# A change to a kernel

A Trainium2 kernel in raw Bass. Each change is traced through the code before it is run; then its result is given, and at the end why.

## The inputs

From the reference program:

~~~python
D_MODEL = 1024
BATCH = 1
SEQ = 512
DEPTH = 1
DEC_BATCH = 1
DEC_SEQ = 64
PAST_LEN = 128
CHUNK = 64
Q_BLOCK = 128
ROPE_THETA = 500000.0
EPS = 1e-6
H_A = 8
Q_LORA = 384
KV_LORA = 256
QK_NOPE = 64
QK_ROPE = 32
V_A = 128
MLA_SCALE = 1.0 / math.sqrt(QK_NOPE + QK_ROPE)
H_B = 8
D_B = 64
V_B = 2 * D_B
ROT_B = D_B // 4
DIFF_SCALE = 1.0 / math.sqrt(D_B)
N_GROUPS = 4
EXP_PER_GROUP = 8
N_EXPERTS = N_GROUPS * EXP_PER_GROUP
TOP_K_IN_GROUP = 2
D_EXPERT = 256
D_PLE = 256
IN_SIZES = (Q_LORA, KV_LORA, QK_ROPE, H_B * 2 * D_B, H_B * 2 * D_B, H_B * V_B, D_MODEL, D_MODEL)
IN_COLS = sum(IN_SIZES)
IN_OFFSETS = tuple(sum(IN_SIZES[:i + 1]) for i in range(len(IN_SIZES) - 1))
kernel_name = 'hybrid_mla_diffattn_hmoe_stream_step'
~~~

The reference program's inputs, by name, type and shape:

~~~text
x_prompt: float32 [1, 512, 1024]
x_sample: float32 [1, 64, 1024]
p_prompt: float32 [1, 1, 512, 256]
p_sample: float32 [1, 1, 64, 256]
cache_mla_ckv: float32 [1, 1, 128, 256]
cache_mla_krope: float32 [1, 1, 128, 32]
cache_diff_k: float32 [1, 1, 128, 8, 2, 64]
cache_diff_v: float32 [1, 1, 128, 8, 128]
g_mix: float32 [1, 1024]
w_in: float32 [1, 1024, 5792]
g_q_lat: float32 [1, 384]
w_uq: float32 [1, 384, 768]
g_kv_lat: float32 [1, 256]
w_uk: float32 [1, 256, 512]
w_uv: float32 [1, 256, 1024]
g_mla_qn: float32 [1, 64]
g_mla_qr: float32 [1, 32]
g_mla_kn: float32 [1, 64]
g_mla_kr: float32 [1, 32]
g_diff_q: float32 [1, 64]
g_diff_k: float32 [1, 64]
lambda_q1: float32 [1, 64]
lambda_k1: float32 [1, 64]
lambda_q2: float32 [1, 64]
lambda_k2: float32 [1, 64]
g_diff_sub: float32 [1, 128]
w_out: float32 [1, 1024, 1024]
g_ffn: float32 [1, 1024]
w_router_grp: float32 [1, 1024, 4]
b_router_grp: float32 [1, 4]
w_router_exp: float32 [1, 1024, 32]
b_router_exp: float32 [1, 32]
w_exp_in: float32 [1, 32, 1024, 512]
w_exp_out: float32 [1, 32, 256, 1024]
g_ple: float32 [1, 1024]
w_ple_gate: float32 [1, 1024, 1024]
w_ple_proj: float32 [1, 256, 1024]
~~~

## The kernel

This version passes the check below. Parts that the changes do not touch are left out, as marked.

~~~python
import math
from contextlib import ExitStack
import numpy as np
import concourse.bass as bass
from concourse import mybir
F32 = mybir.dt.float32
F32R = mybir.dt.float32r
I32 = mybir.dt.int32
U32 = mybir.dt.uint32
ACT = mybir.ActivationFunctionType
ALU = mybir.AluOpType
AX = mybir.AxisListType
P = 128
D = 1024
# ... lines 15 to 17 left out
TILES = PT + 1
# ... lines 19 to 24 left out
H = 8
QL, KVL, NOPE, RD = 384, 256, 64, 32
# ... lines 27 to 44 left out
class Item:
    def __init__(self, name, kind, src, col, width, kt, tiles, lhs, split, half=0):
        self.name, self.kind, self.src, self.col, self.width = name, kind, src, col, width
        self.kt, self.tiles, self.lhs, self.split, self.half = kt, tiles, lhs, split, half
def plan():
# ... lines 50 to 55 left out
    first = [Item("q_lat", "norm", "w_in", columns["q_lat"], QL, 8, TILES, "act", True),
# ... lines 57 to 63 left out
    latent = [Item("uk", "norm", "w_uk", 0, 512, 2, TILES + 1, "ckv", False), uv[0], uq[0], uv[1], uq[1]]
# ... lines 65 to 67 left out
    return first, latent, out, ple
def number(keys):
    return {k: i for i, k in enumerate(keys)}
def trunk(nc, a, o):
    first, latent, outp, ple = plan()
    phases = [first, latent, outp, ple]
    items = [c for ph in phases for c in ph]
    start = {id(ph): sum(len(x) for x in phases[:i]) for i, ph in enumerate(phases)}
    units = number([(i, t) for i, c in enumerate(items) for t in range(c.tiles)])
    granules = number([(i, g) for i, c in enumerate(items) if c.split for g in range(c.kt // 2)])
    normed = number([(i, t) for i, c in enumerate(items) if c.kind == "norm" for t in range(c.tiles)])
    normitems = number([i for i, c in enumerate(items) if c.kind == "norm"])
    RAW, RING = 3, 2
    QZ = 3
    RSUM = 6
# ... lines 83 to 88 stand in the diff
        c = items[i]
        return 2 if c.name == "uk" else 1 if c.kind == "norm" else 0
    tgroups = [("x", t, s) for t in range(TILES) for s in range(2)]
# ... lines 92 to 101 stand in the diff
    tg = number(tgroups)
    with ExitStack() as ctx:
        def sb(name, shape, dt=F32, c=ctx):
            return c.enter_context(nc.sbuf_tensor(name, shape, dt))
        def sem(name):
            return ctx.enter_context(nc.semaphore(name))
        def dram(name, shape, dt=F32):
            return nc.dram_tensor(name, shape, dt, kind="Internal").ap()
        acc = ctx.enter_context(nc.psum_tensor("acc", [P, 6, 512], F32))
        tp = ctx.enter_context(nc.psum_tensor("tp", [P, 2, 512], F32))
        va_rows = dram("va_rows", [TOK + P, D])
        hn_rows = dram("hn_rows", [REAL, D])
        y_rows = dram("y_rows", [NASSIGN, D])
        pj_rows = dram("pj_rows", [TOK, D])
        ident = sb("ident", [P, P])
# ... lines 117 to 128 left out
        gates = sb("gates", [P, TILES, 2 * D], c=early)
# ... lines 130 to 132 left out
        qT = sb("qT", [P, H, SEQ + DEC], c=early)
        kT = sb("kT", [P, H, KEYS], c=early)
# ... lines 135 to 178 left out
        before = sb("before", [P, P], c=route)
# ... lines 180 to 211 left out
        zeroed = sem("zeroed")
# ... lines 213 to 215 left out
        t_done, t_copied, hi_copied, pt_copied = sem("t_done"), sem("t_copied"), sem("hi_copied"), sem("pt_copied")
# ... lines 217 to 224 left out
        o_done = {p: sem(f"o_done_{p}") for p in "ba"}
        comb_done = {p: sem(f"comb_done_{p}") for p in "ba"}
        sqo_done, ro_done = sem("sqo_done"), sem("ro_done")
        merged_done = sem("merged_done")
        sub_done = sem("sub_done")
        ld_h = sem("ld_h")
        dve_own, act_own, pool_own = sem("dve_own"), sem("act_own"), sem("pool_own")
        copied = number([k for k in tgroups if k[0] not in ("attn_b", "attn_a", "hn")])
        pt = number([k for k in tgroups if k[0] in ("attn_b", "attn_a")])
        def wait_group_copied(eng, key):
            if key in copied:
                eng.wait_ge(t_copied, copied[key] + 1)
# ... lines 237 to 240 left out
        def wait_bank_for(eng, key):
            if tg[key] >= 2:
                wait_group_copied(eng, tgroups[tg[key] - 2])
        def dmas_of(i):
            return {"ckv": 2, "dk": 1, "dv": 1, "uv": 1}.get(items[i].name, 0)
        def out_count(i, t):
            return sum(dmas_of(n) for n in range(i + 1) if items[n].tiles > t)
# ... lines 248 to 257 left out
        def kas(t):
            flat = [pr, prT, qz][max(t - 3, 0)][:, :, :, :].rearrange("p a b c -> p (a b c)")
            at = t * H * HD if t < 4 else 0
            return flat[:, at:at + H * HD]
        def wait_slot_free(eng, i, t):
            before = [n for n in range(i) if uses_zs(n) and items[n].tiles > t]
            if not before:
                return
            n = before[-1]
            c = items[n]
            if c.kind == "norm" and c.name != "uk":
                eng.wait_ge(t_done, tg[(n, t, subs(n) - 1)] + 1)
            if c.name == "uk":
                eng.wait_ge(y_done, y_index[(n, t)] + 1)
            if c.kind in ("residual", "ple"):
                eng.wait_ge(y_done, y_index[(n, t)] + 1)
            if c.name == "proj":
                eng.wait_ge(pj_sent[t], 16)
            if out_count(n, t):
                eng.wait_ge(outz[t], 16 * out_count(n, t))
# ... lines 278 to 287 stand in the diff
            return 2 if ph == "b" else 4
        def probs(ph, n, c):
            return pr[:, n % 3, c, :] if ph == "b" else pr[:, n % 3, (n // 3) % 2, :]
        def prob_slots(ph):
            return 3 if ph == "b" else 6
        def y_norm_of_phase(ph):
            return sum(c.tiles for x in phases[:phases.index(ph) + 1] for c in x if c.kind == "norm")
        hi_index = number([k for k in tgroups if k[0] in ("x", "merged", "pe", "hp")])
        y_index = number([(i, t) for i, c in enumerate(items) if c.kind in ("norm", "residual", "ple")
                          for t in range(c.tiles)])
        def groups(i):
            return {"q_lat": [(0, 1, QL, QL, 1.0)],
                    "ckv": [(0, 1, KVL, KVL, 1.0), (KVL, 1, RD, RD, 1.0)],
                    "dq": [(0, 8, DB, DB, DIFF_SCALE ** 2)],
                    "dk": [(0, 8, DB, DB, 1.0)],
# ... lines 303 to 311 left out
        def wait_ring_free(eng, n):
# ... lines 313 to 317 left out
            else:
                eng.wait_ge(z_done, units[(i, items[i].tiles - 1)] + 1)
# ... lines 320 to 625 left out
        def late_vector(dve, link, halve_lo, split_lo, run):
# ... lines 627 to 633 left out
            link(dve.tensor_tensor(R["le"], lgt[:, :, NG:NG + NE],
                                   b_r[:, NG:NG + NE].unsqueeze(1).broadcast_to([P, TILES, NE]), ALU.add))
            link(dve.tensor_tensor(R["lg"][:, :, 0:NG], lgt[:, :, 0:NG],
                                   b_r[:, 0:NG].unsqueeze(1).broadcast_to([P, TILES, NG]), ALU.add))
# ... lines 638 to 648 left out
            link(dve.tensor_scalar(R["pen"], R["pen"], -1.0, BIG, ALU.add, ALU.mult))
            le3 = R["le"].rearrange("p t (g e) -> p (t g) e", e=EPG)
            link(dve.tensor_tensor(le3, le3, R["pen"].rearrange("p t g -> p (t g)").unsqueeze(2).broadcast_to(
                [P, TILES * NG, EPG]), ALU.add))
# ... lines 653 to 671 left out
            dve.tensor_tensor(R["hot"][:, 0:TILES, :], R["hot1"][:, 0, :, :], R["hot1"][:, 1, :, :], ALU.add).then_inc(hot_done, 1)
            dve.wait_ge(grp_exp, 1)
            link(dve.tensor_reduce(R["gsum"], R["e_grp"], AX.X, ALU.add))
            link(dve.reciprocal(R["gsum"], R["gsum"]))
            dve.wait_ge(exp2_out, 1)
            link(dve.tensor_scalar(R["d2"], R["e2"], 1.0, None, ALU.add))
# ... lines 678 to 685 left out
            link(dve.tensor_reduce(R["cnt"], R["more"], AX.X, ALU.add))
            link(dve.tensor_tensor_scan(R["cum"], ones[:, 0:NE], R["cnt"], 0.0, ALU.mult, ALU.add))
            link(dve.tensor_tensor(R["startof"], R["cum"], R["cnt"], ALU.subtract))
            link(dve.tensor_scalar(R["startof"], R["startof"], float(NE - 1), None, ALU.add))
# ... lines 690 to 692 left out
            link(dve.tensor_tensor(R["later"], R["later"], io_e.unsqueeze(1).broadcast_to([P, TILES, NE]), ALU.add))
            link(dve.scalar_tensor_tensor(R["slotbase"], R["later"], float(SLOTS), ranks[:, 0:TILES, :], ALU.mult,
                                          ALU.add))
# ... lines 696 to 698 left out
            for j in range(2):
                ins = dve.tensor_reduce(R["slot"][:, j * TILES:j * TILES + TILES], R["hot1"][:, j, :, :], AX.X,
                                        ALU.add)
            link(ins)
            for j in range(2):
                ins = dve.tensor_tensor(R["slot"][:, j * TILES:j * TILES + TILES],
                                        R["slot"][:, j * TILES:j * TILES + TILES], token[:, :, 2], ALU.add)
# ... lines 706 to 710 left out
            link(dve.tensor_reduce(R["nge"], R["ge"], AX.X, ALU.add))
            link(dve.scalar_tensor_tensor(R["slot"], R["nge"], -float(P), R["slot"], ALU.mult, ALU.add))
            link(dve.tensor_scalar(R["slot"], R["slot"], float(P), None, ALU.add))
            dve.tensor_tensor(R["in_block"], R["slot"].unsqueeze(2).broadcast_to([P, n2, P]),
                              io128.unsqueeze(1).broadcast_to([P, n2, P]), ALU.is_equal)
            for j in range(2):
# ... lines 717 to 720 left out
                dve.scalar_tensor_tensor(what[:, :, PAIRS:2 * PAIRS], ohb, float(REAL * j), what[:, :, 0:PAIRS],
                                         ALU.mult, ALU.add)
# ... lines 723 to 729 left out
            link(dve.tensor_reduce(R["ge"][:, 0, 0:more], cmp_, AX.X, ALU.add))
# ... lines 731 to 733 left out
            dve.tensor_scalar(n_blocks[:, 0:1], R["cum"][0:1, NE - 1:NE], float(NE), None, ALU.add)
            dve.wait_ge(plan_done, 1)
            pl3 = acc[:, 0, 0:3 * PAIRS].rearrange("p (a b) -> p a b", b=PAIRS)
            dve.tensor_scalar(R["pl"][:, 0, :], pl3[:, 0, :], -1.0, 0.0, ALU.add, ALU.max)
            link(dve.tensor_scalar(R["pl"][:, 1, :], pl3[:, 1, :], 0.0, 4.0 * NASSIGN, ALU.is_equal, ALU.mult))
            link(dve.tensor_tensor(R["pl"][:, 1, :], pl3[:, 1, :], R["pl"][:, 1, :], ALU.add))
            link(dve.tensor_scalar(R["pl"][:, 1, :], R["pl"][:, 1, :], -1.0, None, ALU.add))
# ... lines 741 to 794 left out
            for t in range(TILES + 2):
                if t < TILES:
                    rows = ROWS[t]
                    if t == 0:
                        dve.wait_ge(ld_y[0], 16)
                        link(dve.tensor_tensor(h[0:rows, t, :], h[0:rows, t, :], ysum[0:rows, t, 1, :], ALU.add))
                    else:
                        dve.wait_ge(y_summed, t)
                    dve.tensor_tensor(h[0:rows, t, :], h[0:rows, t, :], ysum[0:rows, t % 3, 0, :],
                                      ALU.add).then_inc(y_added, 1)
# ... lines 805 to 816 left out
        def late_gpsimd(pool, link, inverse_rms):
            pool.memset(ones[:, :], 1.0).then_inc(ones_set, 1)
            for t in range(TILES):
                pool.wait_ge(h_sq, TILES + t + 1)
                link(pool.tensor_tensor(sum_h[:, t:t + 1], ss_h[:, 2 * t:2 * t + 1], ss_h[:, 2 * t + 1:2 * t + 2],
                                        ALU.add))
# ... lines 823 to 864 left out
            for t in range(TILES + 1):
                if t < TILES:
# ... lines 867 to 870 left out
                    pool.tensor_tensor(ysum[0:rows, t % 3, 0, :], ysum[0:rows, t % 3, 0, :],
                                       ysum[0:rows, t % 3, 1, :], ALU.add).then_inc(y_summed, 1)
# ... lines 873 to 883 left out
        last_first = len(first) - 1
# ... lines 885 to 893 left out
        def _(sp):
            for t in range(TILES):
                sp.dma_start(gates[0:ROWS[t], t, 0:D], a["x"][t * P:t * P + ROWS[t], :]).then_inc(ld_x[t], 16)
# ... lines 897 to 909 left out
            for j, name in enumerate(("lambda_q1", "lambda_k1", "lambda_q2", "lambda_k2")):
                sp.dma_start(zs[:, 5, 64 * j:64 * j + 64], a[name].partition_broadcast(P)).then_inc(ld_const, 16)
            sp.dma_start(gates[:, 0, D:2 * D], a["cache_k"]).then_inc(ld_const, 16)
            sp.dma_start(gates[:, 1, D:D + KVL], a["cache_ckv"]).then_inc(ld_const, 16)
            sp.dma_start(krope[:, CACHE, :], a["cache_krope"]).then_inc(ld_const, 16)
            every = [(i, g) for i in range(len(first)) for g in range(items[i].kt // 2)][2:]
            for n, (i, g) in enumerate(every):
# ... lines 917 to 924 left out
            first_dv = next(i for i, c in enumerate(first) if c.name == "dv")
            for hd in range(H):
# ... lines 927 to 929 left out
                if hd % (H // 2) == 0:
# ... lines 931 to 939 left out
                sp.wait_ge(outz[t], 16 * out_count(last_latent, t))
            o_first = start[id(outp)]
            rest = [(i, g) for i in phase_items(outp) for g in range(items[i].kt // 2)]
            for hd in range(H):
                cols = slice(hd * VB, hd * VB + VB)
                if hd >= 2:
                    sp.wait_ge(pv_done["a"], TILES * (hd - 1))
                else:
                    sp.wait_ge(pv_done["b"], TILES * H)
                sp.dma_start(vh[:, hd % 2, :, :],
                             va_rows.rearrange("(t p) n -> p t n", p=P)[:, :, cols]).then_inc(ld_v[hd % 2], 16)
                if hd == 1:
                    for i, g in rest[:RAW]:
                        load_granule(sp, i, g)
            sp.wait_ge(s_done["a"], H * TILES)
            for t in range(TILES):
                sp.dma_start(ptok[0:ROWS[t], t, :], a["p"][t * P:t * P + ROWS[t], :]).then_inc(ld_p, 16)
            sp.wait_ge(t_copied, copied[("merged", TILES - 1, 1)] + 1)
            for t in range(TILES):
                sp.dma_start(h[0:ROWS[t], t, :], a["x"][t * P:t * P + ROWS[t], :]).then_inc(ld_h, 16)
            for i, g in rest[RAW:]:
                load_granule(sp, i, g)
            late_sync(sp)
        def key_tiles(t):
            if t < PT:
                return [(j, P, j * P) for j in range(t + 1)]
            return [(CACHE, PAST, SEQ), (PT, DEC, SEQ + PAST)]
        @block.tensor
        def _(pe):
            pe.wait_ge(ld_start, 32)
            def turn(key, blocks, rows=P, cols=P, pitch=P):
                wait_bank_for(pe, key)
                bank = tg[key] % 2
                for j, src in enumerate(blocks):
                    last = pe.transpose(tp[0:cols, bank, j * P:j * P + rows], src, ident[0:rows, 0:rows])
                last.then_inc(t_done, 1)
            def multiply(i, between):
                c = items[i]
                lo_name = {"act": {0: "x", 2: "merged", 3: "hp"}.get(
                    next(n for n, ph in enumerate(phases) if c in ph)), "pe": "pe"}.get(c.lhs)
                steps = c.kt // 2 if c.split else 1
                for g in range(steps):
                    if c.split:
                        pe.wait_ge(lo_done, granules[(i, g)] + 1)
                    for t in range(c.tiles):
                        bank = acc[:, t, 0:c.width]
                        rows = slice(t * P, t * P + P)
                        if g == 0:
                            if lo_name:
                                wait_group_copied(pe, (lo_name, t, 0 if lo_name == "pe" else 1))
                            before = [n for n in range(i) if items[n].tiles > t]
# ... lines 991 to 1012 left out
            def transposes(i, tiles=range(TILES + 1)):
                c = items[i]
                if c.kind != "norm":
                    return
                for t in tiles:
                    if t >= c.tiles:
                        continue
                    pe.wait_ge(y_done, y_index[(i, t)] + 1)
                    z = zs[:, t, :]
                    if c.name == "uq":
                        turn((i, t, 0), [z[:, j * HD:j * HD + HD] for j in range(4)], cols=HD)
                    elif c.name == "uk":
                        for s in range(2):
                            turn((i, t, s), [kas(t)[:, j * HD:j * HD + HD] for j in range(4 * s, 4 * s + 4)], cols=HD)
                    else:
                        n = {"q_lat": 3, "ckv": 2}.get(c.name, 4)
                        turn((i, t, 0), [z[:, j * P:j * P + P] for j in range(n)])
            def turn_cache():
                pe.wait_ge(ld_const, 16 * NCONST)
                for s in range(2):
                    turn(("cache_k", 0, s), [gates[:, 0, D + j * P:D + j * P + P] for j in range(4 * s, 4 * s + 4)])
                turn(("cache_ckv", 0, 0), [gates[:, 1, D + j * P:D + j * P + P] for j in range(2)])
            def run(ph):
                ids = phase_items(ph)
                for i in ids:
                    def between(g):
                        if i - 2 in ids and deferred(i - 2):
                            if items[i].split:
                                transposes(i - 2, DEFERRED[g])
                            else:
                                transposes(i - 2)
                    multiply(i, between)
                    if i == 0:
# ... lines 1046 to 1056 stand in the diff
                        pe.wait_ge(exp_done[ph], maps * (n + 1 - bank_uses(ph)))
                    if ph == "b":
                        pe.wait_ge(qz_done, n + 1)
                    for c in range(maps):
                        bank = score_bank(ph, n, c)
                        lhs = qz[:, n % QZ, c, 0:ROWS[t]] if ph == "b" else qT[:, hd, t * P:t * P + ROWS[t]]
                        mm = pe.matmul(acc[0:ROWS[t], bank, 0:nk], lhs, kT[:, hd, k0:k0 + nk],
                                       start=True, stop=(t == PT))
                        if t < PT:
                            mm = pe.matmul(acc[:, bank, nk - CHUNK:nk], mask[:, 0:P], mask[:, P:P + CHUNK],
                                           start=False, stop=True)
                    mm.then_inc(s_done[ph], 1)
                def turn_probs(n):
                    hd, t = unit(n)
                    if ph == "b":
# ... lines 1072 to 1077 left out
                    for j, (_, nk, _) in enumerate(key_tiles(t)):
# ... lines 1079 to 1082 left out
                def values(n):
                    hd, t = unit(n)
                    pe.wait_ge(pt_copied, pt[(name, n, 0)] + 1)
                    if n % TILES == 0:
                        pe.wait_ge(ld_v[hd % 2], 48 * (hd // 2 + 1) if ph == "b" else 48 * 4 + 16 * (hd // 2 + 1))
                    if n >= 2:
                        pe.wait_ge(o_done[ph], n - 1)
                        if ph == "b":
                            pe.wait_ge(sqo_done, n - 1)
                    kt_ = key_tiles(t)
                    for j, (slot, nk, _) in enumerate(kt_):
                        mm = pe.matmul(acc[0:ROWS[t], 4 + n % 2, 0:VB], prT[0:nk, n % 2, j, 0:ROWS[t]],
                                       vh[0:nk, hd % 2, slot, :], start=(j == 0), stop=(j == len(kt_) - 1))
                    mm.then_inc(pv_done[ph], 1)
                n_units = H * TILES
                lag = LAG[ph]
                for n in range(n_units + lag + 1):
                    if n < n_units:
# ... lines 1101 to 1106 stand in the diff
                pe.wait_ge(xn_done, t + 1)
                for s in range(2):
                    turn(("x", t, s), [gates[:, t, j * P:j * P + P] for j in range(4 * s, 4 * s + 4)])
            run(first)
            pe.wait_ge(z_copied, units[(last_first, TILES - 1)] + 1)
            pe.wait_ge(t_copied, copied[(last_norm(first), TILES - 1, 0)] + 1)
            attention("b", 2)
            pe.wait_ge(exp_done["b"], 2 * H * TILES)
            pe.wait_ge(o_done["b"], H * TILES)
            pe.wait_ge(sqo_done, H * TILES)
# ... lines 1117 to 1129 stand in the diff
            pe.wait_ge(zeroed, 3)
            for t in range(TILES):
                turn(("pe", t, 0), [ptok[:, t, j * P:j * P + P] for j in range(2)])
            run(outp)
            late_tensor(pe, turn, run)
        @block.scalar
        def _(act):
            own = [0]
            def link(ins):
                own[0] += 1
                ins.then_inc(act_own, 1)
                act.wait_ge(act_own, own[0])
            def split_hi(i, g):
                c, n = items[i], granules[(i, g)]
                act.wait_ge(ld_raw[n % RAW], 16 * (n // RAW + 1))
# ... lines 1145 to 1147 left out
            def copy_out(i, tiles=range(TILES + 1)):
                c = items[i]
                for t in tiles:
                    if t >= c.tiles:
# ... lines 1152 to 1161 left out
                    elif c.kind == "gate":
                        at = (0 if c.name == "ga" else D) + 512 * c.half
                        act.activation(gates[:, t, at:at + 512], src, ACT.Sigmoid).then_inc(z_copied, 1)
                    else:
                        act.activation(embed_tile(1, t), src, ACT.Copy).then_inc(z_copied, 1)
            def squares(i):
# ... lines 1168 to 1170 left out
                for t in range(c.tiles):
# ... lines 1172 to 1182 left out
            def run(ph, halved=0):
                ids = list(phase_items(ph))
                for i in ids + [ids[-1] + 1]:
                    steps = items[i].kt // 2 if i in ids and items[i].split else 0
                    done = halved if i == ids[0] else 0
                    if steps > 0 >= done:
                        split_hi(i, 0)
                    if i - 1 == residual_last and i - 1 in ids:
# ... lines 1191 to 1195 left out
                    if i - 1 in ids:
# ... lines 1197 to 1199 left out
                    if i - 1 in ids:
# ... lines 1201 to 1203 left out
                    if i - 1 == start[id(outp)] and i in ids:
                        act.wait_ge(ss_done, y_norm_of_phase(latent))
# ... lines 1206 to 1212 left out
            for t in range(TILES):
# ... lines 1214 to 1218 left out
                act.activation(zs[:, 0:2, :].rearrange("p a b -> p (a b)"), gates[:, t, 0:D], ACT.Square,
# ... lines 1220 to 1225 left out
            run(first)
            def attention(ph, maps):
                name = "attn_" + ph
                n_units = H * TILES
                def exps(n):
                    hd, t = unit(n)
# ... lines 1232 to 1240 left out
                def copy_turned(n):
                    hd, t = unit(n)
                    rows, bank = ROWS[t], tg[(name, n, 0)] % 2
                    act.wait_ge(t_done, tg[(name, n, 0)] + 1)
                    if n >= 2:
                        act.wait_ge(pv_done[ph], n - 1)
                    if t < PT:
                        act.activation(prT[:, n % 2, 0:t + 1, :],
                                       tp[:, bank, 0:(t + 1) * P].rearrange("p (k r) -> p k r", r=P),
                                       ACT.Copy).then_inc(pt_copied, 1)
                    else:
                        act.activation(prT[:, n % 2, 0, 0:rows], tp[:, bank, 0:rows], ACT.Copy)
                        act.activation(prT[0:DEC, n % 2, 1, 0:rows], tp[0:DEC, bank, P:P + rows],
                                       ACT.Copy).then_inc(pt_copied, 1)
                def square_out(n):
                    hd, t = unit(n)
# ... lines 1257 to 1260 left out
                    act.activation(sq[0:rows, 0:VB], acc[0:rows, 4 + n % 2, 0:VB], ACT.Square,
                                   accum_out=ss_o[0:rows, t * H + hd:t * H + hd + 1]).then_inc(sqo_done, 1)
                lag = LAG[ph]
                for n in range(n_units + lag + 1):
                    if lag <= n < n_units + lag:
                        copy_turned(n - lag)
                    if n > lag and ph == "b":
                        square_out(n - lag - 1)
                    if n < n_units:
                        exps(n)
            act.wait_ge(ss_done, y_norm_of_phase(first))
            attention("b", 2)
            act.wait_ge(sqo_done, H * TILES)
            act.wait_ge(t_done, tg[("attn_b", H * TILES - 1, 0)] + 1)
# ... lines 1275 to 1281 stand in the diff
                halve_hi("pe", 0, t, 2, phi)
            run(outp)
            late_scalar(act, link, halve_hi, split_hi, run)
        @block.vector
        def _(dve):
            own = [0]
            def link(ins):
                own[0] += 1
                ins.then_inc(dve_own, 1)
                dve.wait_ge(dve_own, own[0])
            def split_lo(i, g):
                c, n = items[i], granules[(i, g)]
                dve.wait_ge(hi_done, n + 1)
                dve.tensor_tensor(wlo[:, n % RING, :, 0:c.width], raw[:, n % RAW, :, 0:c.width],
                                  whi[:, n % RING, :, 0:c.width].bitcast(F32), ALU.subtract).then_inc(lo_done, 1)
            def halve_lo(name, s, t, n, hi, lo):
                dve.wait_ge(hi_copied, hi_index[(name, t, s)] + 1)
                cols = (slice(4 * s, 4 * s + n), slice(t * P, t * P + P))
                dve.tensor_tensor(lo[:, cols[0], cols[1]],
                                  tp[:, tg[(name, t, s)] % 2, 0:n * P].rearrange("p (k r) -> p k r", r=P),
                                  hi[:, cols[0], cols[1]].bitcast(F32), ALU.subtract).then_inc(t_copied, 1)
            def copy_group(key, dst, rows, n, width):
                dve.wait_ge(t_done, tg[key] + 1)
                src = tp[0:rows, tg[key] % 2, 0:n * P].rearrange("p (k r) -> p k r", r=P)[:, :, 0:width]
                dve.tensor_copy(dst, src).then_inc(t_copied, 1)
            def copy_turned(i, tiles=range(TILES + 1)):
                c = items[i]
                if c.kind != "norm":
                    return
                for t in tiles:
                    if t >= c.tiles:
                        continue
                    q = slice(t * P, t * P + ROWS[t]) if t < TILES else None
                    k = slice(KCOL[t], KCOL[t] + (ROWS[t] if t < TILES else P))
                    hs = slice(4 * c.half, 4 * c.half + 4)
                    if c.name == "q_lat":
                        copy_group((i, t, 0), q_latT[:, :, t * P:t * P + P], P, 3, P)
                    elif c.name == "ckv":
                        copy_group((i, t, 0), ckvT[:, :, t * P:t * P + P], P, 2, P)
                    elif c.name == "dq":
                        copy_group((i, t, 0), qT[:, hs, q], P, 4, ROWS[t])
                    elif c.name == "dk":
                        copy_group((i, t, 0), kT[:, hs, k], P, 4, ROWS[t])
                    elif c.name == "uq":
                        copy_group((i, t, 0), qT[0:HD, hs, q], HD, 4, ROWS[t])
                    else:
                        for s in range(2):
                            copy_group((i, t, s), kT[0:HD, 4 * s:4 * s + 4, k], HD, 4, ROWS[t] if t < TILES else P)
            def sums_of(i):
# ... lines 1331 to 1336 left out
                if m >= 2:
                    old = list(normitems)[m - 2]
                    dve.wait_ge(rstd_done, y_norm[(old, items[old].tiles - 1)] + 1)
                for t in range(c.tiles):
                    dve.wait_ge(sq_done, y_norm[(i, t)] + 1)
                    at = t * total
                    for n, g in enumerate(gs):
                        ins = dve.tensor_reduce(ss_z[m % 2][:, at:at + g[1]], grouped(sq[:, :], g), AX.X, ALU.add)
                        at += g[1]
                    ins.then_inc(ss_done, 1)
            def rotate(t, z, n, half):
# ... lines 1348 to 1354 left out
                return dve.tensor_tensor(z, r[0], r[1], ALU.add)
            def normalise(i, tiles):
                c = items[i]
                if c.kind != "norm":
                    return
                gs = groups(i)
                total = sum(g[1] for g in gs)
                m = normitems[i]
                for t in tiles:
                    dve.wait_ge(rstd_done, y_norm[(i, t)] + 1)
                    z = zs[:, t, :]
                    r = r_z[m % 2][:, t * total:t * total + total]
                    if c.name in ("q_lat", "ckv"):
                        gain = {"q_lat": gq_lat, "ckv": gkv}[c.name]
                        for n, (off, _, size, _, _) in enumerate(gs):
                            ins = dve.scalar_tensor_tensor(z[:, off:off + size], z[:, off:off + size], r[:, n:n + 1],
                                                           gain[:, off:off + size], ALU.mult, ALU.mult)
                        if c.name == "ckv":
                            link(ins)
                            link(rotate(t, z[:, KVL:KVL + RD].unsqueeze(1), 1, RD // 2))
                            ins = dve.tensor_copy(krope[:, t, :], z[:, KVL:KVL + RD])
                        ins.then_inc(y_done, 1)
                        continue
                    names = {"dq": ["diff_q"], "dk": ["diff_k"], "uq": ["mla_qn", "mla_qr"], "uk": ["mla_kn"]}[c.name]
                    at = 0
                    for g, nm in zip(gs, names):
                        ins = dve.tensor_tensor(grouped(z, g), grouped(z, g),
                                                r[:, at:at + g[1]].unsqueeze(2).broadcast_to([P, g[1], g[2]]), ALU.mult)
                        at += g[1]
                    link(ins)
                    if c.name == "uk":
                        keys = kas(t).rearrange("p (h s) -> p h s", s=HD)
                    for g, nm in zip(gs, names):
                        dst = grouped(z, g) if c.name != "uk" else keys[:, :, 0:NOPE]
                        ins = dve.tensor_tensor(dst, grouped(z, g),
                                                gvec[:, gv[nm], 0:g[2]].unsqueeze(1).broadcast_to([P, g[1], g[2]]),
                                                ALU.mult)
                    if c.name == "uk":
                        ins = dve.tensor_copy(keys[:, :, NOPE:HD],
                                              krope[:, t, :].unsqueeze(1).broadcast_to([P, H, RD]))
                    elif c.name == "uq":
                        link(ins)
                        ins = rotate(t, grouped(z, gs[1]), 4, RD // 2)
                    else:
                        link(ins)
                        ins = rotate(t, z.rearrange("p (n s) -> p n s", s=DB)[:, :, 0:ROT], 8, ROT // 2)
                    ins.then_inc(y_done, 1)
            def add_residual(i, t):
# ... lines 1403 to 1407 left out
                dve.tensor_tensor(hh, hh, zs[:, t, :], ALU.add).then_inc(y_done, 1)
# ... lines 1409 to 1417 left out
            def finish(i, tiles):
                c = items[i]
                normalise(i, tiles)
                if c.kind == "residual" and i != residual_last:
                    for t in tiles:
                        add_residual(i, t)
                if c.kind == "ple":
                    for t in tiles:
                        cols = slice(512 * c.half, 512 * c.half + 512)
                        dve.wait_ge(z_copied, units[(i, t)] + 1)
                        link(dve.tensor_tensor(pj[:, t, cols], pj[:, t, cols], zs[:, t, :], ALU.mult))
                        dve.tensor_tensor(h[:, t, cols], h[:, t, cols], pj[:, t, cols], ALU.add).then_inc(y_done, 1)
            def run(ph, halved=0):
                ids = list(phase_items(ph))
                for i in ids + [ids[-1] + 1, ids[-1] + 2]:
# ... lines 1433 to 1446 stand in the diff
                    if spread:
                        copy_turned(i - 2, DEFERRED[0])
                    if i - 1 in ids:
                        sums_of(i - 1)
                    if steps > 2:
                        split_lo(i, 2)
                    if spread:
                        copy_turned(i - 2, DEFERRED[1])
                    if n:
                        finish(i - 1, range(0, n // 2 + 1))
                    if steps > 3:
                        split_lo(i, 3)
                    if spread:
                        copy_turned(i - 2, DEFERRED[2])
# ... lines 1461 to 1464 left out
            for t in range(TILES + 1):
                if t < TILES:
                    dve.wait_ge(x_rstd, t + 1)
                    dve.scalar_tensor_tensor(gates[:, t, 0:D], gates[:, t, 0:D], r_x[:, t:t + 1], grow[:, :],
# ... lines 1469 to 1471 left out
                        halve_lo("x", s, t - 1, 4, lhi, llo)
            dve.wait_ge(ld_const, 16 * NCONST)
            lq = zs[:, 5, :]
            for j in range(2):
                dve.tensor_tensor_reduce(rot[:, j, 0:64], lq[:, 128 * j:128 * j + 64], lq[:, 128 * j + 64:128 * j + 128],
                                         1.0, 0.0, ALU.mult, ALU.add, lamv[:, j:j + 1]).then_inc(lam_dots, 1)
            def first_extras():
                for s in range(2):
                    copy_group(("cache_k", 0, s), kT[:, 4 * s:4 * s + 4, SEQ:SEQ + PAST], P, 4, P)
                copy_group(("cache_ckv", 0, 0), ckvT[:, :, TOK:TOK + P], P, 2, P)
                dve.wait_ge(lam_exp, 1)
                link(dve.tensor_tensor(lamv[:, 4:5], lamv[:, 3:4], lamv[:, 2:3], ALU.subtract))
                dve.tensor_scalar(pair[:, 1:2], lamv[:, 4:5], -LAM_INIT, None, ALU.add)
                dve.tensor_scalar(pair[:, 0:1], lamv[:, 4:5], 0.0, 1.0, ALU.mult, ALU.add)
# ... lines 1486 to 1491 stand in the diff
                    hd, t = unit(n)
                    rows, nk, b = ROWS[t], sum(r for _, r, _ in key_tiles(t)), score_bank(ph, n, 0)
                    dve.wait_ge(s_done[ph], n + 1)
                    if n >= bank_uses(ph):
                        dve.wait_ge(exp_done[ph], maps * (n + 1 - bank_uses(ph)))
                    dve.tensor_reduce(negmax[0:rows, b:b + maps], acc[0:rows, b:b + maps, 0:nk], AX.X, ALU.max,
                                      negate=True).then_inc(nm_done[ph], 1)
                def combine(n):
                    hd, t = unit(n)
                    rows, nk, b = ROWS[t], sum(r for _, r, _ in key_tiles(t)), score_bank(ph, n, 0)
                    q = 2 * (n % RSUM)
                    dve.wait_ge(exp_done[ph], maps * (n + 1))
                    rr = rsum[0:rows, q:q + maps]
                    ins = dve.reciprocal(rr, sums[0:rows, b:b + maps])
                    if ph == "a":
                        ins.then_inc(comb_done[ph], 1)
                        return
                    link(ins)
                    link(dve.tensor_tensor(rr, rr, pair[0:rows, :], ALU.mult))
                    p0, p1 = probs(ph, n, 0)[0:rows, 0:nk], probs(ph, n, 1)[0:rows, 0:nk]
# ... lines 1512 to 1517 stand in the diff
                    dve.wait_ge(pv_done[ph], n + 1)
                    out = acc[0:rows, 4 + n % 2, 0:VB]
                    if ph == "b":
                        dve.wait_ge(sqo_done, n + 1)
                        g = gates[0:rows, t, D + hd * VB:D + hd * VB + VB]
                        dve.tensor_tensor(g, out, g, ALU.mult).then_inc(o_done[ph], 1)
                    else:
                        g = gates[0:rows, t, hd * VB:hd * VB + VB]
                        dve.wait_ge(comb_done[ph], n + 1)
                        dve.scalar_tensor_tensor(g, out, rsum[0:rows, 2 * (n % RSUM):2 * (n % RSUM) + 1], g, ALU.mult,
                                                 ALU.mult).then_inc(o_done[ph], 1)
                lag = LAG[ph]
                for n in range(n_units + lag + 1):
                    if n < n_units:
                        maxima(n)
                    if 1 <= n <= n_units:
# ... lines 1534 to 1548 stand in the diff
                halve_lo("pe", 0, t, 2, phi, plo)
            run(outp)
            late_vector(dve, link, halve_lo, split_lo, run)
        @block.gpsimd
        def _(pool):
            own = [0]
            def link(ins):
                own[0] += 1
                ins.then_inc(pool_own, 1)
                pool.wait_ge(pool_own, own[0])
            def inverse_rms(dst, src, n, size, eps_scale=1.0):
                f = eps_scale
                link(pool.tensor_scalar(src, src, 1.0 / (size * f), EPS / f, ALU.mult, ALU.add))
                return pool.tensor_tensor(dst, src, neghalf[:, 0:n], ALU.pow)
            link(pool.memset(small[:, :], 0.0))
            link(pool.memset(neghalf[:, :], -0.5))
            link(pool.memset(qz[:, :, :, :], 0.0))
            pool.memset(gates[DEC:P, PT, 0:D], 0.0).then_inc(zeroed, 1)
# ... lines 1567 to 1571 left out
            def factors(i):
                c, gs, m = items[i], groups(i), normitems[i]
                total = sum(g[1] for g in gs)
                if m >= 2:
                    before = list(normitems)[m - 2]
                    pool.wait_ge(y_done, y_index[(before, items[before].tiles - 1)] + 1)
                for t in range(c.tiles):
                    pool.wait_ge(ss_done, y_norm[(i, t)] + 1)
                    at = t * total
                    for off, k, size, _, f in gs:
                        part_ = ss_z[m % 2][:, at:at + k]
                        link(pool.tensor_scalar(part_, part_, 1.0 / (size * f), EPS / f, ALU.mult, ALU.add))
# ... lines 1584 to 1588 left out
            def send(i):
# ... lines 1590 to 1592 left out
                for t in range(c.tiles):
# ... lines 1594 to 1608 left out
            for i in phase_items(first):
# ... lines 1610 to 1612 left out
            pool.wait_ge(t_copied, copied[(last_norm(first), TILES - 1, 0)] + 1)
            for n in range(H * TILES):
                hd, t = unit(n)
# ... lines 1616 to 1621 left out
            pool.wait_ge(sqo_done, H * TILES)
            pool.memset(qT[HD:P, :, :], 0.0).then_inc(q_zeroed, 1)
            pool.wait_ge(q_zeroed, 1)
            for i in phase_items(latent):
                if items[i].kind == "norm":
                    factors(i)
                send(i)
            inverse_rms(r_o, ss_o, H * TILES, VB).then_inc(ro_done, 1)
            pool.wait_ge(ro_done, 1)
            pool.wait_ge(o_done["b"], H * TILES)
            for t in range(TILES):
                heads = gates[:, t, D:2 * D].rearrange("p (h v) -> p h v", v=VB)
                link(pool.tensor_tensor(heads, heads, r_o[:, t * H:t * H + H].unsqueeze(2).broadcast_to([P, H, VB]),
                                        ALU.mult))
                pool.tensor_tensor(heads, heads, gvec[:, gv["diff_sub"], :].unsqueeze(1).broadcast_to([P, H, VB]),
                                   ALU.mult).then_inc(sub_done, 1)
                pool.wait_ge(sub_done, t + 1)
            pool.wait_ge(s_done["a"], H * TILES)
            pool.memset(ptok[DEC:P, PT, :], 0.0).then_inc(zeroed, 1)
            pool.wait_ge(zeroed, 2)
            pool.wait_ge(t_copied, copied[("merged", TILES - 1, 1)] + 1)
            pool.memset(h[DEC:P, PT, :], 0.0).then_inc(zeroed, 1)
            pool.wait_ge(zeroed, 3)
            late_gpsimd(pool, link, inverse_rms)
def constants():
    pos = np.concatenate([np.arange(SEQ), PAST + np.arange(DEC), np.zeros(TOK - SEQ - DEC)]).astype(np.float32)
    parts = []
    for r in (RD, ROT):
        half = r // 2
        inv = np.float32(ROPE_THETA) ** (-np.arange(half, dtype=np.float32) * np.float32(2.0 / r))
        ang = pos[:, None] * inv[None, :]
        c, s = np.cos(ang), np.sin(ang)
        parts += [c, c, -s, s]
    iota = np.zeros((1, 320), np.float32)
    iota[0, 0:P] = np.arange(P)
    iota[0, P:P + 32] = P * np.arange(32)
    iota[0, 160:192] = SLOTS * np.arange(32)
    iota[0, 192:192 + NE] = np.arange(NE)
# ... lines 1660 to 1669 left out
def kernel(**inputs):
# ... lines 1671 to 1674 left out
    arrays = {
# ... lines 1676 to 1679 left out
        "w_in": flat("w_in", D, -1), "w_uq": flat("w_uq", QL, H * HD), "w_uk": flat("w_uk", KVL, H * NOPE),
# ... lines 1681 to 1700 left out
    for who, n in (("p", SEQ), ("s", DEC)):
        res += [g["ckv_" + who].reshape(1, 1, n, KVL), g["kr_" + who].reshape(1, 1, n, RD),
                g["dk_" + who].reshape(1, 1, n, H, 2, DB), g["dv_" + who].reshape(1, 1, n, H, VB)]
    return tuple(res)
~~~

## The check

Each version is built for the chip and then run in the instruction-level simulator with its race detector on. The run must end, and the outputs must be finite and agree with the reference within bounds. A version can fail by a data race, a semaphore race, a deadlock, NaN or inf, wrong values, a read of memory that it has not written, or a refusal by the build. The simulator fills memory that was never written with NaN and refuses most reads of bytes that still belong to an earlier tile.

## Change 1, to the kernel above

~~~diff
--- before.py
+++ after.py
@@ -83,6 +83,10 @@
     DEFERRED = [range(0, 2), range(2, 4), range(4, TILES), range(0)]
     EG, ERING = 12, 6
     PAIRS = (NBLK + 1) // 2
+    TILE_ORDER = [0, 3, 4, 2, 1]
+    LAG = {"b": 3, "a": 4}
+    NORM_AT = {2 * t + 1: t for t in range(TILES)}
+    TURN_AT = {2 * t + 4: t for t in range(TILES)}
     LATE_SLOT = 8
     EARLY = 2
     def subs(i):
@@ -92,10 +96,12 @@
     tgroups += [("cache_k", 0, 0), ("cache_k", 0, 1), ("cache_ckv", 0, 0)]
     tgroups += [(i, t, s) for i in range(len(first)) for t in range(items[i].tiles) for s in range(subs(i))]
     tgroups += [("attn_b", n, 0) for n in range(H * TILES)]
-    tgroups += [(i, t, s) for i in range(len(first), len(first) + len(latent))
-                for t in range(items[i].tiles) for s in range(subs(i))]
-    tgroups += [("attn_a", n, 0) for n in range(H * TILES)]
-    tgroups += [("merged", t, s) for t in range(TILES) for s in range(2)]
+    last_uq = len(first) + len(latent) - 1
+    tgroups += [(i, t, s) for i in range(len(first), last_uq) for t in range(items[i].tiles) for s in range(subs(i))]
+    for n in range(H * TILES + LAG["a"]):
+        tgroups += [("attn_a", n - LAG["a"], 0)] if n >= LAG["a"] else []
+        tgroups += [(last_uq, TURN_AT[n], 0)] if n in TURN_AT else []
+    tgroups += [("merged", t, s) for t in TILE_ORDER for s in range(2)]
     tgroups += [("pe", t, 0) for t in range(TILES)]
     tgroups += [("hn", t, s) for t in range(TILES) for s in range(2)]
     tgroups += [("hp", t, s) for t in range(TILES) for s in range(2)]
@@ -278,10 +284,8 @@
         y_norm = number([(i, t) for i, c in enumerate(items) if c.kind == "norm" for t in range(c.tiles)])
         def last_norm(ph):
             return [i for i in phase_items(ph) if items[i].kind == "norm"][-1]
-        TILE_ORDER = [0, 3, 4, 2, 1]
         def unit(n):
             return n // TILES, TILE_ORDER[n % TILES]
-        LAG = {"b": 3, "a": 4}
         def score_bank(ph, n, c):
             return 2 * (n % 2) + c if ph == "b" else n % 4
         def bank_uses(ph):
@@ -1046,11 +1050,14 @@
                         turn_cache()
                     if i - 1 in ids and not deferred(i - 1):
                         transposes(i - 1)
-                transposes(ids[-1])
+                if ids[-1] != last_uq:
+                    transposes(ids[-1])
             def attention(ph, maps):
                 name = "attn_" + ph
                 def scores(n):
                     hd, t = unit(n)
+                    if ph == "a" and n == n_units // 2:
+                        pe.wait_ge(t_copied, copied[(last_uq, TILES - 1, 0)] + 1)
                     kt_ = key_tiles(t)
                     k0, nk = kt_[0][2], sum(r for _, r, _ in kt_)
                     if n >= bank_uses(ph):
@@ -1101,6 +1108,8 @@
                         scores(n)
                     if lag <= n < n_units + lag:
                         turn_probs(n - lag)
+                    if ph == "a" and n in TURN_AT:
+                        transposes(last_uq, [TURN_AT[n]])
                     if n > lag:
                         values(n - lag - 1)
             for t in range(TILES):
@@ -1117,13 +1126,13 @@
             pe.wait_ge(ld_wu, 48)
             run(latent)
             pe.wait_ge(z_copied, units[(start[id(outp)] - 1, TILES - 1)] + 1)
-            pe.wait_ge(t_copied, copied[(last_norm(latent), TILES - 1, 0)] + 1)
+            pe.wait_ge(t_copied, copied[(last_uq - 2, TILES - 1, 0)] + 1)
             pe.wait_ge(q_zeroed, 1)
             attention("a", 1)
             pe.wait_ge(exp_done["a"], H * TILES)
             pe.wait_ge(o_done["a"], H * TILES)
-            for t in range(TILES):
-                pe.wait_ge(merged_done, t + 1)
+            for k, t in enumerate(TILE_ORDER):
+                pe.wait_ge(merged_done, k + 1)
                 for s in range(2):
                     turn(("merged", t, s), [gates[:, t, j * P:j * P + P] for j in range(4 * s, 4 * s + 4)])
             pe.wait_ge(ld_p, 16 * TILES)
@@ -1275,7 +1284,7 @@
             run(latent)
             act.wait_ge(t_done, tg[(start[id(latent)], TILES, 1)] + 1)
             attention("a", 1)
-            for t in range(TILES):
+            for t in TILE_ORDER:
                 for s in range(2):
                     halve_hi("merged", s, t, 4, lhi2)
             for t in range(TILES):
@@ -1433,14 +1442,14 @@
                     done = halved if i == ids[0] else 0
                     steps = items[i].kt // 2 if i in ids and items[i].split else 0
                     spread = steps == 4 and i - 2 in ids and deferred(i - 2)
-                    n = items[i - 1].tiles if i - 1 in ids else 0
+                    n = items[i - 1].tiles if i - 1 in ids and i - 1 != last_uq else 0
                     if steps > 0 >= done:
                         split_lo(i, 0)
                     if i - 1 == residual_last and i in ids:
                         normalise_h()
                     if i == 1:
                         first_extras()
-                    if i - 2 in ids and not spread:
+                    if i - 2 in ids and not spread and i - 2 != last_uq:
                         copy_turned(i - 2)
                     if steps > 1 >= done:
                         split_lo(i, 1)
@@ -1486,6 +1495,11 @@
                 link(dve.tensor_scalar(gvec[:, gv["diff_sub"], :], gvec[:, gv["diff_sub"], :], 1.0 - LAM_INIT, None,
                                        ALU.mult))
             run(first)
+            def last_queries(n):
+                if n in NORM_AT:
+                    normalise(last_uq, [NORM_AT[n]])
+                if n - 1 in TURN_AT:
+                    copy_turned(last_uq, [TURN_AT[n - 1]])
             def attention(ph, maps):
                 n_units = H * TILES
                 def maxima(n):
@@ -1512,6 +1526,12 @@
                     link(dve.tensor_scalar(p1, p1, rsum[0:rows, q + 1:q + 2], None, ALU.mult))
                     dve.scalar_tensor_tensor(p0, p0, rsum[0:rows, q:q + 1], p1, ALU.mult,
                                              ALU.add).then_inc(comb_done[ph], 1)
+                def merge(n):
+                    t = unit(n)[1]
+                    dve.wait_ge(o_done["a"], n + 1)
+                    dve.wait_ge(sub_done, t + 1)
+                    dve.tensor_tensor(gates[:, t, 0:D], gates[:, t, 0:D], gates[:, t, D:2 * D],
+                                      ALU.add).then_inc(merged_done, 1)
                 def gate_out(n):
                     hd, t = unit(n)
                     rows = ROWS[t]
@@ -1534,15 +1554,14 @@
                         combine(n - 1)
                     if n > lag:
                         gate_out(n - lag - 1)
+                        if ph == "a" and n - lag - 1 >= n_units - TILES:
+                            merge(n - lag - 1)
+                    if ph == "a":
+                        last_queries(n)
             attention("b", 2)
             run(latent)
             attention("a", 1)
-            dve.wait_ge(o_done["a"], H * TILES)
-            for t in range(TILES):
-                dve.wait_ge(sub_done, t + 1)
-                dve.tensor_tensor(gates[:, t, 0:D], gates[:, t, 0:D], gates[:, t, D:2 * D],
-                                  ALU.add).then_inc(merged_done, 1)
-            for t in range(TILES):
+            for t in TILE_ORDER:
                 for s in range(2):
                     halve_lo("merged", s, t, 4, lhi2, llo2)
             for t in range(TILES):
~~~

### Trace

1. The diff, hunk by hunk.
 - Constants: `TILE_ORDER` and `LAG` move up; `NORM_AT` = {1:0, 3:1, 5:2, 7:3, 9:4}, `TURN_AT` = {4:0, 6:1, 8:2, 10:3, 12:4}.
 - `tgroups`: the groups of `last_uq` (`uq[1]`) are interleaved with `attn_a`; the `merged` groups follow [0, 3, 4, 2, 1]. This renumbers `tg`, `copied` and `hi_index`.
 - Old local `TILE_ORDER` and `LAG` removed.
 - PE `run`: the final transposes of `last_uq` are skipped. `scores` gains a `t_copied` wait at n = 20.
 - PE attention: `transposes(last_uq, ...)` at `TURN_AT`.
 - PE before attention a: waits for the copy of `last_uq - 2`; merged turns go in the new order.
 - ACT and DVE merged halving go in the new order.
 - DVE `run`: normalise and copy of `last_uq` skipped; `last_queries` and `merge` added within attention a, and the old merge loop removed.

2. Is `tgroups` the order in which PE issues its turns? The list at n = 4 has attn_a 0, then uq t0; n = 5 has attn 1; n = 6 has attn 2, uq t1; n = 12 has attn 8, uq t4; n = 43 has attn 39. PE at trip n runs `turn_probs(n - lag)` and then `transposes(last_uq, [TURN_AT[n]])`. The same order holds, so `t_done` counts and the bank `tg % 2` agree.

3. Can the two tp banks deadlock? At n = 6, the second group before attn 2 is uq t0. Its copy is issued by DVE at n = 5 through `if n - 1 in TURN_AT`, after `gate_out(0)`. That needs `values(0)`, which PE issues at n = 5. At n = 14, attn 10 needs uq t4, copied at DVE n = 13 after `gate_out(8)`, whose `values(8)` is at PE n = 13. PE is never waiting on its own later trip, so no cycle appears.

4. Does normalisation come in time? `last_queries(9)` does `NORM_AT[9]` = tile 4, `y_done` going to `y_index[(last_uq, 4)] + 1`. PE asks for it at n = 12. DVE trip 9 needs `values(4)`, PE trip 9. The factors come from Pool, which runs `factors(last_uq)` in the latent loop before anything from attention a; `sums_of(i - 1)` still runs for `last_uq`. The skipped part is only `finish` (n = 0) and `copy_turned`; each tile gets both later, once.

5. Can scores read qT before it is written? Heads 4 to 7 begin at n = 20 = n_units // 2 and PE waits `copied[(last_uq, TILES - 1, 0)] + 1` there. Heads 0 to 3 are covered by `last_uq - 2` = `uq[0]`, which DVE copies after uk. Writes to `qT[0:HD, 4:8]` are disjoint from the heads being read until then. The wait at n = 20 is met by DVE trip 13. `zs` keeps the last queries until the transposes; `wait_slot_free` for later items waits `t_done` at the new `tg` value.

6. Does `merge` start too early? For n - 5 ≥ 35 the unit is head 7, tiles 0, 3, 4, 2, 1. It waits `o_done["a"]` at n + 1, which includes all earlier heads of that tile as units n - 5k, and `sub_done` at t + 1, which Pool raises independently of attention a. `merged_done` rises in `TILE_ORDER`, and PE waits k + 1 for the k-th tile of the same list. The count closes this.

7. Do `copied` and `hi_index` for merged match the writers? ACT and DVE both iterate `for t in TILE_ORDER`, s = 0 then 1. The groups are numbered (0,0), (0,1), (3,0), (3,1), (4,0), (4,1), (2,0), (2,1), (1,0), (1,1). `multiply` waits `wait_group_copied` per tile with its own key, so tile 1 gets the last value. Closed for PE.

8. Which unchanged waits named a merged key as "the last"? SP has `sp.wait_ge(t_copied, copied[("merged", TILES - 1, 1)] + 1)` before the loads of `h`, and Pool has `pool.wait_ge(t_copied, copied[("merged", TILES - 1, 1)] + 1)` before `pool.memset(h[DEC:P, PT, :], 0.0)`. TILES - 1 is 4. Before the change, (4,1) was the tenth of ten merged groups, so these waits meant that all merged transposes were finished. Now (4,1) is the sixth; four groups, tiles 2 and 1, come after it. No hunk touches either wait.

9. What do those four groups read? `turn(("merged", t, s), [gates[:, t, j * P:j * P + P] ...])` reads `gates[:, 2, 0:D]` and `gates[:, 1, 0:D]`. `turn` of (2,0) waits only for the copy of (4,0), and (1,1) waits for (2,1). So when `t_copied` passes the (4,1) value, PE still has up to four groups to read from gates.

10. Does `h` share bytes with gates? `gates` is entered on the `early` stack, as are `qT` and `kT`. The allocation of `h` is in lines left out. The printed waits speak about it: `ptok` is loaded after only `s_done["a"]`, the last read of qT and kT, whereas `h` is held back further until the merged copies. At that point one new fact is that the transposes out of gates are over; the `h` load from `a["x"]` has no data dependency on merged. That delay is explained by `h` lying over early memory that gates still occupies. Sizes agree: gates is 5 * 2048 * 4 = 40960 bytes per partition, and `h`, five tiles of 1024 floats, is 20480. Laid from the start of gates, `h[:, 2]` would cover `gates[:, 1, 0:D]` and `h[:, 4]` would cover `gates[:, 2, 0:D]`, exactly the tiles left. The exact offset is not printed.

11. Does another line order the loads behind those reads? On SP what precedes is the `s_done["a"]` wait and the ptok DMAs, neither of which depends on merged tiles 2 and 1. On Pool, `zeroed` 2 is its own. PE itself waits `zeroed` 3 only after its merged turns are issued, which orders PE behind Pool and not the reverse. The Trainium skill's architecture page says engines run in parallel and only semaphores order them. Nothing closes it.

12. Weighing: turn order, bank reuse, qT, zs and merge all close on counts. The open place is the stale last-key wait in SP and Pool: writes to `h` can overlap PE reads of gates tiles 2 and 1, with nothing ordering them. The race detector would be expected to report this before wrong values are compared. The residual doubt is the unseen address of `h`. The forecast is a data race.

Verdict before the run: it fails with a data race (chance of passing: 17 in 100).

### Result

The version failed with a data race.

~~~text
RaceCondition: Single-core race (core 0)
WRITE(h) without proper synchronization with prior op READ(gates) which is PE instruction #2374, but this WRITE is only synchronized with PE instructions through #2373.
Prior Instruction I-3893 :  PE Matmult wait:S[t_copied]>=70 out=[dt.float32@tp_set+512:[[1024, 128], [1, 128]]] in=[dt.float32@ident_set:[[128, 128], [1, 128]], dt.float32@gates_set+4096:[[10240, 128], [1, 128]]] start_tensor_calc=True stop_tensor_calc=True is_transpose=True tile_size=(128, 128) tile_position=(0, 0) 
Current Instruction I-9683 :  PL Memset wait:S[t_copied]>=71 out=[dt.float32@h_set+331776:[[5120, 64], [1, 1024]]] mode=Const constant=0  update:S[zeroed]++1
~~~

## Trying a fix

Step 8 found it. Pool's `h` memset waits for 71, the copy of merged (4, 1); PE #2374, itself waiting for 70, reads `gates_set+4096`, tile 2, which follows in `TILE_ORDER`. Both Pool and SP must wait for the final merged group, (1, 1).

~~~diff
--- before.py
+++ after.py
@@ -959,5 +959,5 @@
             for t in range(TILES):
                 sp.dma_start(ptok[0:ROWS[t], t, :], a["p"][t * P:t * P + ROWS[t], :]).then_inc(ld_p, 16)
-            sp.wait_ge(t_copied, copied[("merged", TILES - 1, 1)] + 1)
+            sp.wait_ge(t_copied, copied[("merged", TILE_ORDER[-1], 1)] + 1)
             for t in range(TILES):
                 sp.dma_start(h[0:ROWS[t], t, :], a["x"][t * P:t * P + ROWS[t], :]).then_inc(ld_h, 16)
@@ -1659,5 +1659,5 @@
             pool.memset(ptok[DEC:P, PT, :], 0.0).then_inc(zeroed, 1)
             pool.wait_ge(zeroed, 2)
-            pool.wait_ge(t_copied, copied[("merged", TILES - 1, 1)] + 1)
+            pool.wait_ge(t_copied, copied[("merged", TILE_ORDER[-1], 1)] + 1)
             pool.memset(h[DEC:P, PT, :], 0.0).then_inc(zeroed, 1)
             pool.wait_ge(zeroed, 3)
~~~

The new key is the tenth merged group, so its count is 75. Its copy follows every merged transpose, hence every read of `gates` there, on both writers of `h`. PE issues those turns before it waits for `zeroed` 3, so no cycle appears. The remaining risk is another stale last-tile wait in left-out lines, or a second overlap hidden by this race; a pass is likely. Chance of passing: 87 in 100.

The patched version passed the check.

The run confirms that no race is reported once both of the first writers of `h`, Pool's memset and SP's loads, wait for the last merged group; the patched version was not run on a chip. The patch cures the fault and keeps the whole change. It gives up only the early start of the `h` writes that the stale key had let in. The SP line was not tested apart from the Pool line, so it is not proven on its own.

## Why change 1 failed

The deciding rule, that engines are ordered only by semaphores, is from the Trainium skill's architecture page. Before the change, (4,1) was the tenth of ten merged groups, so the same two waits stood behind every merged transpose and held the writes to `h` behind PE's reads of `gates`. A chip can be harmed too: the write can land before PE reads the merged rows.

The trace in hindsight. Steps 8 and 9 decided it, and the message bears out their count. Step 10 rested on left-out allocation lines and inferred the sharing from the waits; the message confirms that `h` overlaps `gates`. Its offset, from the start of `gates`, fits the reported pair but is not printed. The message does not speak of the SP half of step 11.

The patched version keeps the rest of the change, so the doubts closed in steps 2 to 7, on turn order, banks, qT and merge, met no complaint from the check there.

To carry over. When a change reorders the keys that number a counting semaphore, look up every unchanged wait that names one key to mean "the last", and check what the later groups still read or write against what the waiting engine, or a DMA that it issues, touches after the wait.
